# A change to a kernel

A Trainium2 kernel in Tile. Each change is traced through the code before it is run; then its result is given, and at the end why.

## The inputs

From the reference program:

~~~python
D_MODEL = 1024
BATCH = 1
SEQ = 1024
DEPTH = 2
GRID_W = 64
CTX_LEN = 256
HEAD_DIM = 64
ROPE_THETA = 10000.0
NORM_EPS = 1e-6
Q_BLOCK = 128
D_FF = 4 * D_MODEL
N_MOD = 6
MIX_HALF = D_MODEL // 2
GLA_HEADS = 4
GLA_DV = MIX_HALF // GLA_HEADS
GLA_DK = GLA_DV // 2
GLA_RANK = 16
GLA_NORMALIZER = 16.0
GLA_CHUNK = 64
GLA_QK = GLA_HEADS * GLA_DK
GLA_V = GLA_HEADS * GLA_DV
GQA_HEADS = MIX_HALF // HEAD_DIM
GQA_KV_HEADS = 2
HY_CH = MIX_HALF
HY_ORDER = 2
HY_SHORT = 3
HY_BANDS = 16
HY_EMB = 2 * HY_BANDS + 1
HY_FFN = 64
HY_TARGET = 1e-2
HY_FAST_PCT = 0.3
HY_SLOW_PCT = 1.5
HY_COLS = (HY_ORDER + 1) * HY_CH
DIFF_HEADS = MIX_HALF // (2 * HEAD_DIM)
DIFF_QK = DIFF_HEADS * 2 * HEAD_DIM
DIFF_V = DIFF_HEADS * 2 * HEAD_DIM
EVEN_COLS = 2 * GLA_QK + 2 * GLA_V + 2 * GLA_RANK + (GQA_HEADS + 2 * GQA_KV_HEADS) * HEAD_DIM
EVEN_MIX = GLA_V + GQA_HEADS * HEAD_DIM
ODD_COLS = HY_COLS + 2 * DIFF_QK + DIFF_V
ODD_MIX = HY_CH + DIFF_V
~~~

The reference program's inputs, by name, type and shape:

~~~text
x: float32 [1, 1024, 1024]
c: float32 [1, 1024]
ctx: float32 [1, 256, 1024]
c_ctx: float32 [1024]
w_ada: float32 [2, 1024, 6144]
b_ada: float32 [2, 6144]
norm_g: float32 [2, 4, 1024]
w_mlp_in: float32 [2, 1024, 4096]
w_mlp_out: float32 [2, 4096, 1024]
ev_w_in: float32 [1, 1024, 2336]
ev_w_lr: float32 [1, 2, 16, 256]
ev_b_lr: float32 [1, 2, 256]
ev_gla_g: float32 [1, 128]
ev_qk_g: float32 [1, 2, 64]
ev_w_out: float32 [1, 1024, 1024]
od_w_in: float32 [1, 1024, 3072]
od_conv_w: float32 [1, 3, 1536]
od_conv_b: float32 [1, 1536]
od_f_w1: float32 [1, 33, 64]
od_f_b1: float32 [1, 64]
od_f_w2: float32 [1, 64, 64]
od_f_b2: float32 [1, 64]
od_f_w3: float32 [1, 64, 2048]
od_hy_bias: float32 [1, 2, 512]
od_lam: float32 [1, 4, 64]
od_diff_g: float32 [1, 128]
od_w_out: float32 [1, 1024, 1024]
~~~

## The kernel

This version passes the check below. Parts that the changes do not touch are left out, as marked.

~~~python
from contextlib import ExitStack
import math
import concourse.bass as bass
import concourse.tile as tile
from concourse import mybir
from concourse._compat import with_exitstack
F32 = mybir.dt.float32
FR = mybir.dt.float32r
U32 = mybir.dt.uint32
ACTF = mybir.ActivationFunctionType
ALU = mybir.AluOpType
AX = mybir.AxisListType
PSUM = bass.MemoryType.PSUM
DRAM = bass.MemoryType.DRAM
D = 1024
# ... lines 16 to 18 left out
NC_T = 2
NX_T = 8
NT = NC_T + NX_T
# ... lines 22 to 26 left out
def f(ap):
    return ap.bitcast(F32)
def setup(g, stack, tc, ins):
# ... lines 30 to 34 left out
    g.small = stack.enter_context(tc.tile_pool(name="small", bufs=4))
    g.dram = stack.enter_context(tc.tile_pool(name="dscr", bufs=1, space=DRAM))
# ... lines 37 to 53 left out
    nc.scalar.activation(e, cc, ACTF.Exp, scale=-1.0)
    nc.vector.tensor_scalar(e, e, 1.0, None, op0=ALU.add)
    nc.vector.reciprocal(e, e)
    nc.vector.tensor_tensor(g.sc, cc.rearrange("p s k -> p k s"), e.rearrange("p s k -> p k s"), op=ALU.mult)
def banks(g, st, name, **bufs):
    g.ps = st.enter_context(g.tc.tile_pool(name=name, bufs=1, space=PSUM, reuse_waits="tile"))
    g.ps_bufs = bufs
def psa(g, shape, dt=F32, name="pa", tag="tr"):
    return g.ps.tile(shape, dt, name=name, tag=tag, bufs=g.ps_bufs[tag])
def psb(g, name="pb"):
    return psa(g, [128, 1024], name=name, tag="pb")
def split(g, hi, lo, src):
    g.nc.scalar.activation(hi, src, ACTF.Copy)
    g.nc.vector.tensor_tensor(lo, src, f(hi), op=ALU.subtract)
def mm3(g, out, terms):
    nc = g.nc
    n = len(terms)
    for i, (ah, al, bh, bl) in enumerate(terms):
# ... lines 72 to 74 left out
def rstd(g, ss, n, dim):
    nc = g.nc
    t = g.small.tile([128, 4, n], F32, name="rs_t", tag=f"rs{n}")
    v, y, a, r = t[:, 0, :], t[:, 1, :], t[:, 2, :], t[:, 3, :]
    nc.vector.tensor_scalar(v, ss, 1.0 / dim, EPS, op0=ALU.mult, op1=ALU.add)
    nc.scalar.activation(y, v, ACTF.Ln)
    nc.scalar.activation(y, y, ACTF.Exp, scale=-0.5)
    nc.vector.scalar_tensor_tensor(a, v, -0.5, y, op0=ALU.mult, op1=ALU.mult)
    nc.vector.tensor_tensor(a, a, y, op=ALU.mult)
    nc.vector.scalar_tensor_tensor(r, a, 1.5, y, op0=ALU.add, op1=ALU.mult)
    return r
MODS = {2: ("G", 1), 3: ("B", None), 4: ("A", 2), 5: ("G", 3), 0: ("B", None), 1: ("A", 0)}
def pipelined(items):
    live = []
    items = iter(items)
    while True:
        item = next(items, None)
        if item is not None:
            live.append([list(item), ()])
        if not live:
            return
        for it in reversed(live):
            it[1] = it[0].pop(0)(*it[1])
        live = [it for it in live if it[0]]
        yield
def mod_rows(g, pool, layer, j, ps, n, tag="ada_row"):
    nc = g.nc
    kind, grow = MODS[j]
    b = pool.tile([2, D], F32, name="ada_b", tag=tag, bufs=3)
    nc.sync.dma_start(out=b[0:n], in_=g.i["b_ada"][layer:layer + 1, j * D:(j + 1) * D].partition_broadcast(n))
    r = pool.tile([2, D], F32, name="ada_r", tag=tag, bufs=3)
    nc.vector.tensor_tensor(r[0:n], ps[0:n], b[0:n], op=ALU.add)
    if grow is not None:
        gr = pool.tile([2, D], F32, name="ada_g", tag=tag, bufs=3)
        nc.sync.dma_start(out=gr[0:n], in_=g.i["norm_g"][layer, grow:grow + 1, :].partition_broadcast(n))
        if kind == "A":
            nc.vector.scalar_tensor_tensor(r[0:n], r[0:n], 1.0, gr[0:n], op0=ALU.add, op1=ALU.mult)
        else:
            nc.vector.tensor_tensor(r[0:n], r[0:n], gr[0:n], op=ALU.mult)
    if kind == "G":
        m = g.dram.tile([n, D], F32, name=f"mods{layer}{j}")
        nc.sync.dma_start(out=m, in_=r[0:n])
        g.mods[layer, j] = m
        return
    ps = psa(g, [128, KT, 2], name="ada_t", tag="pb")
    for k in range(KT):
        nc.tensor.transpose(ps[:, k, 0:n], r[0:n, k * 128:(k + 1) * 128], g.ident[0:n, 0:n])
    c = g.const.tile([128, KT, 2], F32, name=f"cols{layer}{j}")
    nc.scalar.copy(c[:, :, 0:n], ps[:, :, 0:n])
    g.cols_of[layer, j] = c
def w_ada(g, layer, j, kt):
    return g.i["w_ada"][layer, kt * 128:(kt + 1) * 128, j * D:(j + 1) * D]
def ada_first(g, pool):
    nc = g.nc
    for j in (1, 0):
        ps = psb(g, "ada_ps")
        for kt in range(KT):
            w = g.wt.tile([128, D], F32, name="w_ada", tag=("whi", "wlo")[kt % 2])
# ... lines 133 to 136 left out
        mod_rows(g, pool, 0, j, ps, 2, "tmp")
def ada_rest(g, pool, chunks, bufs=3):
    nc = g.nc
    for layer, j in chunks:
        n = 2 if layer == 0 or j < 2 else 1
        acc = [pool.tile([128, D], F32, name="ada_acc", tag="ada_acc", bufs=2) for _ in range(n)]
        for kt in range(KT):
            w = pool.tile([128, D], F32, name="w_ada", tag="w_ada", bufs=bufs)
            nc.sync.dma_start(out=w, in_=w_ada(g, layer, j, kt))
            for s in range(n):
                if kt == 0:
                    nc.vector.tensor_scalar(acc[s], w, g.sc[:, 0, s:s + 1], None, op0=ALU.mult)
                else:
                    nc.vector.scalar_tensor_tensor(acc[s], w, g.sc[:, kt, s:s + 1], acc[s], op0=ALU.mult, op1=ALU.add)
            yield
        ps = psb(g, "ada_ps")
        for s in range(n):
            hi = pool.tile([128, D], FR, name="ada_hi", tag="ada_hi")
            lo = pool.tile([128, D], FR, name="ada_lo", tag="ada_lo")
            nc.scalar.activation(hi, acc[s], ACTF.Copy)
            nc.gpsimd.tensor_tensor(lo, acc[s], f(hi), op=ALU.subtract)
            for h in range(2):
                sl = slice(h * 512, h * 512 + 512)
                for w, x in enumerate((hi, lo)):
                    nc.tensor.matmul(ps[0:n, sl], g.cols[:, s, 0:n], x[:, sl],
                                     start=(s == 0 and w == 0), stop=(s == n - 1 and w == 1))
        mod_rows(g, pool, layer, j, ps, n)
        yield
def mod(g, pool, layer, j, streams, name="mod", **kw):
    out = []
    for s in streams:
        o = pool.tile([128, D], F32, name=name, **kw)
        g.nc.sync.dma_start(out=o, in_=g.mods[layer, j][s:s + 1, :].partition_broadcast(128))
        out.append(o)
    return out
def weave(main, *others):
    due = [0.0] * len(others)
    for _ in main:
        for i, (gen, rate) in enumerate(others):
            due[i] += rate
            while due[i] >= 1.0:
                due[i] -= 1.0
                next(gen, None)
# ... lines 180 to 190 stand in the diff
        self.x = []
        for i in range(2):
            hi = pool.tile([128, KT, 512], FR, name="ftx_hi", tag="ftx_hi", bufs=2)
            lo = pool.tile([128, KT, 512], FR, name="ftx_lo", tag="ftx_lo", bufs=2)
            self.x.append((hi, lo))
    def dst(self, t, k0, nk):
        if t < NC_T:
            sl = slice(t * 128, t * 128 + 128)
            return self.c[:, k0:k0 + nk, 0, sl], self.c[:, k0:k0 + nk, 1, sl]
        hi, lo = self.x[(t - NC_T) // 4]
        sl = slice((t - NC_T) % 4 * 128, (t - NC_T) % 4 * 128 + 128)
        return hi[:, k0:k0 + nk, sl], lo[:, k0:k0 + nk, sl]
    def lhs(self, t, kt):
        if t < NC_T:
            sl = slice(t * 128, t * 128 + 128)
            return self.c[:, kt, 0, sl], self.c[:, kt, 1, sl]
        hi, lo = self.x[(t - NC_T) // 4]
        sl = slice((t - NC_T) % 4 * 128, (t - NC_T) % 4 * 128 + 128)
        return hi[:, kt, sl], lo[:, kt, sl]
def to_feat(g, ft, t, src, k0=0, nk=KT):
    nc = g.nc
    for q in range(0, nk, 4):
        ps = psa(g, [128, 4, 128], name="tr_ps")
        for k in range(4):
            nc.tensor.transpose(ps[:, k, :], src[:, (q + k) * 128:(q + k + 1) * 128], g.ident)
        hi, lo = ft.dst(t, k0 + q, 4)
        split(g, hi, lo, ps)
def to_feat_mod(g, pool, ft, t, h, layer, j, bufs=2):
    nc = g.nc
    s = 1 if t < NC_T else 0
    a, b = g.cols_of[layer, j + 1], g.cols_of[layer, j]
    for q in range(0, KT, 4):
        ps = psa(g, [128, 4, 128], name="tr_ps")
        for k in range(4):
            nc.tensor.transpose(ps[:, k, :], h[:, (q + k) * 128:(q + k + 1) * 128], g.ident)
        hi, lo = ft.dst(t, q, 4)
        m = pool.tile([128, 4, 128], F32, name="tfm", tag="tfm", bufs=bufs)
        for k in range(4):
            ak, bk = a[:, q + k, s:s + 1], b[:, q + k, s:s + 1]
            if k % 2:
                nc.scalar.activation(m[:, k, :], ps[:, k, :], ACTF.Identity, bias=bk, scale=ak)
            else:
                nc.vector.tensor_scalar(m[:, k, :], ps[:, k, :], ak, bk, op0=ALU.mult, op1=ALU.add)
        split(g, hi, lo, m)
def w_tiles(g, w, pieces, n):
    nc = g.nc
    out = []
    for k2 in range(KT // 2):
# ... lines 239 to 245 left out
        hi = g.wt.tile([128, 2, n], FR, name="w_hi", tag="whi")
        lo = g.wt.tile([128, 2, n], FR, name="w_lo", tag="wlo")
        split(g, hi, lo, raw)
        for k in range(2):
            out.append((hi[:, k, :], lo[:, k, :]))
    return out
def start(t, stages):
    return (lambda: stages[0](t),) + stages[1:]
def proj(g, ft, w, blocks):
    wts = {}
    lag = max(len(b[2]) for b in blocks)
    def product(i, n, t):
        if i not in wts:
            wts[i] = w_tiles(g, w, blocks[i][0], n)
        ps = psa(g, [128, 512], name="pj_ps", tag="ac")
        mm3(g, ps[:, 0:n], [ft.lhs(t, kt) + wts[i][kt] for kt in range(KT)])
        return t, ps[:, 0:n]
    for i, (pieces, tiles, before, after) in enumerate(blocks):
        n = sum(p[1] for p in pieces)
        for t in tiles:
            first = before or (lambda t: (t,),) * lag
            mm = (lambda t, i=i, n=n: product(i, n, t),)
            yield start(t, first + mm + after)
def x_rows(ap, t):
# ... lines 270 to 272 left out
    if t < NC_T:
        return c[t * 128:(t + 1) * 128, :]
    return x[(t - NC_T) * 128:(t - NC_T + 1) * 128, :]
# ... lines 276 to 280 left out
def in_proj0(g, ftp):
    nc = g.nc
    src = (g.i["ctx"][0], g.i["x"][0])
    g.p0 = [g.dram.tile([128, GQA_Q], F32, name=f"p0_{t}") for t in range(NT)]
    g.gq = [g.dram.tile([128, 8, 128], F32, name=f"gq_{t}") for t in range(NT)]
    g.gk = g.dram.tile([128, 4, NT * 128], F32, name="gk")
    g.gv = g.dram.tile([128, NT, 256], F32, name="gv")
    w = g.i["ev_w_in"][0]
    ft = FeatT(g, ftp, True)
    with ExitStack() as st:
        stg = st.enter_context(g.tc.tile_pool(name="ip_stg", bufs=3, reuse_waits="tile"))
        pr = st.enter_context(g.tc.tile_pool(name="ip_pr", bufs=1, reuse_waits="tile"))
        gq = pr.tile([128, 64], F32, name="gq_gq")
        gk = pr.tile([128, 64], F32, name="gq_gk")
        nc.sync.dma_start(out=gq, in_=g.i["ev_qk_g"][0, 0:1, :].partition_broadcast(128))
        nc.sync.dma_start(out=gk, in_=g.i["ev_qk_g"][0, 1:2, :].partition_broadcast(128))
        tabs = rope_tables(g, pr, "tq")
        def head_prep(src, nh, t, gain):
            r = head_rstd(g, pr, src, nh, 64)
            nc.vector.tensor_tensor(src, src, r.unsqueeze(2).to_broadcast([128, nh, 64]), op=ALU.mult)
            nc.gpsimd.tensor_tensor(src, src, gain.unsqueeze(1).to_broadcast([128, nh, 64]), op=ALU.mult)
            if t < NC_T:
                return src
            return rope(g, pr, src, nh, tabs[0][:, t - NC_T, :], tabs[1][:, t - NC_T, :])
        def keep(c0):
            def go(t, ps):
                st = stg.tile([128, 512], F32, name="stg", tag="stg")
                nc.scalar.copy(st, ps)
                nc.scalar.dma_start(out=g.p0[t][:, c0:c0 + 512], in_=st)
            return go,
        def prep_kv(t, ps):
# ... lines 312 to 314 left out
            vs = pr.tile([128, 2, 2, 64], FR, name="v_st", tag="v_st")
            split(g, vs[:, :, 0, :], vs[:, :, 1, :], st[:, 160:288].rearrange("p (h d) -> p h d", d=64))
            nc.sync.dma_start(out=g.gv[:, t, :], in_=f(vs).rearrange("p h w d -> p (h w d)"))
            o = head_prep(st[:, 32:160].rearrange("p (h d) -> p h d", d=64), 2, t, gk)
            ks = pr.tile([128, 2, 2, 2, 64], FR, name="k_st", tag="x_st", bufs=2)
            for h in range(2):
                split(g, ks[:, h, 0], ks[:, h, 1], o[:, h:h + 1, :].to_broadcast([128, 2, 64]))
            return t, ks
        def turn_kv(t, ks):
            ps = psa(g, [128, 4, 128], FR, name="kt_ps")
            to_heads(g, ps, lambda i: ks[:, i // 2, i % 2].rearrange("p a d -> p (a d)"), 4)
            kT = pr.tile([128, 4, 128], FR, name="kT", tag="x_T")
            nc.scalar.copy(kT, ps)
            nc.scalar.dma_start(out=g.gk[:, :, t * 128:(t + 1) * 128], in_=f(kT))
        def prep_q(t, ps):
# ... lines 330 to 332 left out
            qs = pr.tile([128, 8, 2, 64], FR, name="q_st", tag="x_st", bufs=2)
            split(g, qs[:, :, 0, :], qs[:, :, 1, :], o)
# ... lines 335 to 343 left out
        with g.tc.tile_pool(name="ip0", bufs=1, reuse_waits="tile") as p0:
            ada_first(g, p0)
            def norm(t):
                x_t = p0.tile([128, D], F32, name="x_in", tag="x_in", bufs=3)
# ... lines 348 to 351 left out
            def turn(t, h):
                to_feat_mod(g, pr, ft, t, h, 0, 0)
                return t,
# ... lines 355 to 359 left out
        bg = st.enter_context(g.tc.tile_pool(name="ip_bg", bufs=1, reuse_waits="tile"))
        weave(pipelined(items), (ada_rest(g, bg, [(0, j) for j in (2, 3, 4, 5)] + [(1, 1), (1, 0)]), 1.35))
# ... lines 362 to 381 left out
def head_rstd(g, pool, src, nh, dim):
# ... lines 383 to 385 left out
    ss = g.small.tile([128, nh], F32, name="hr_ss", tag=f"hr_ss{nh}")
    nc.vector.tensor_reduce(ss, sq, axis=AX.X, op=ALU.add)
# ... lines 388 to 411 left out
def gqa(g, y_put):
    nc = g.nc
    with ExitStack() as st:
# ... lines 415 to 417 left out
        pr = st.enter_context(g.tc.tile_pool(name="gq_pr", bufs=2))
# ... lines 419 to 502 left out
def gla(g, st, y_put):
    nc = g.nc
    cs = st.enter_context(g.tc.tile_pool(name="gl_c", bufs=1, reuse_waits="tile"))
    wk = st.enter_context(g.tc.tile_pool(name="gl_w", bufs=2, reuse_waits="tile"))
# ... lines 507 to 522 left out
    for i in range(2):
        lrT.append(cs.tile([33, 128], F32, name=f"lrT{i}"))
        nc.vector.memset(lrT[i][32:33, :], 1.0)
        qblk.append(cs.tile([128, 4, 2, 128], F32, name=f"qblk{i}"))
        vblk.append(cs.tile([128, 4, 2, 128], F32, name=f"vblk{i}"))
        ab.append(cs.tile([128, 4, 2, 128], F32, name=f"ab{i}"))
# ... lines 529 to 533 left out
    def gate(src):
# ... lines 535 to 543 left out
    def decay(t, b, p, lr):
# ... lines 545 to 550 left out
        nc.scalar.activation(la, gk, ACTF.Abs)
        nc.scalar.activation(la, la, ACTF.Exp, scale=-1.0)
        nc.scalar.activation(la, la, ACTF.Ln, bias=1.0)
        nc.vector.scalar_tensor_tensor(la, gk, 0.0, la, op0=ALU.min, op1=ALU.subtract)
        return t, b, p, la
    def weights(t, b, p, la):
        la4 = gate(la)
        bps = psa(g, [128, 512], name="b_ps", tag="ac")
        eps = psa(g, [128, 512], name="e_ps", tag="ac")
        for z in range(2):
            nc.tensor.matmul(gate(bps)[:, :, z, :], tri[:, z, :], la4[:, :, z, :], start=True, stop=True)
            nc.tensor.matmul(gate(eps)[:, :, z, :], tri[:, 2 + z, :], la4[:, :, z, :], start=True, stop=True)
# ... lines 563 to 565 left out
        nc.scalar.activation(eb, bps, ACTF.Exp)
        nc.scalar.activation(ei, bps, ACTF.Exp, scale=-1.0)
        nc.scalar.activation(ee, eps, ACTF.Exp)
# ... lines 569 to 571 left out
        nc.vector.tensor_tensor(gate(qi), gate(eb), q4.unsqueeze(2).to_broadcast([128, 4, 2, 64]), op=ALU.mult)
        kb = k4.unsqueeze(2).to_broadcast([128, 4, 2, 64])
        nc.vector.tensor_tensor(gate(ei), gate(ei), kb, op=ALU.mult)
        nc.gpsimd.tensor_tensor(gate(ee), gate(ee), kb, op=ALU.mult)
        return t, b, eb, ei, ee, qi
    def turn(t, b, eb, ei, ee, qi):
        v = wk.tile([128, 4, 128], F32, name="gl_v", tag="gl_v", bufs=3)
        nc.sync.dma_start(out=v, in_=vcols(t))
        qps = psa(g, [128, 4, 128], name="qT_ps")
        for h in range(4):
            nc.tensor.transpose(qps[:, h, :], qi[:, h * 128:(h + 1) * 128], g.ident)
        qinT[t] = cs.tile([128, 4, 128], F32, name=f"qinT{t}")
        nc.scalar.copy(qinT[t], qps)
        nc.scalar.copy(qblk[b][0:64, :, 0, :], qps[0:64])
        nc.vector.tensor_copy(qblk[b][64:128, :, 1, :], qps[64:128])
        kps = psa(g, [128, 4, 128], name="kT_ps")
        for h in range(4):
            nc.tensor.transpose(kps[:, h, :], ei[:, h * 128:(h + 1) * 128], g.ident)
        kinT = wk.tile([128, 4, 128], F32, name="gl_kinT", tag="gl_kinT")
        nc.scalar.copy(kinT, kps)
        tps = psa(g, [128, 4, 128], name="eT_ps")
        for h in range(4):
            nc.tensor.transpose(tps[:, h, :], eb[:, h * 128:(h + 1) * 128], g.ident)
        nc.vector.tensor_copy(dec[0:64, t], tps[0:64, :, 63:128:64])
        nc.vector.tensor_copy(dec[64:128, t], tps[64:128, :, 0:128:64])
        return t, b, ee, kinT, v
    def inner(t, b, ee, kinT, v):
# ... lines 599 to 606 left out
        nc.gpsimd.tensor_tensor(aT, ab[b][:, :, 0, :], ab[b][:, :, 1, :], op=ALU.add)
        return t, b, ee, v, aT
    def fwd_next(t, c):
        if c == 0:
            return slot[t], 1
        return (slot[t + 1], 0) if t + 1 < NT else None
    def bwd_next(t, c):
        if c == 1:
            return slot[t], 0
        if t == 0:
            return slot[NT - 1], 1
        return None if t == NC_T else (slot[t - 1], 1)
    def states(t, b, ee, v, aT):
# ... lines 620 to 626 left out
        nc.scalar.activation(o_in[t], ops, ACTF.Copy, scale=0.125)
        for c in (1, 0):
# ... lines 629 to 632 left out
            if nx:
                for h in range(4):
                    nc.vector.scalar_tensor_tensor(
                        nx[0][64:128, nx[1], h, :], slot[t][64:128, c, h, :], dec[64:128, t, h, c:c + 1],
                        kv[64:128, h, c, :], op0=ALU.mult, op1=ALU.add)
    def forward(t):
        for c in range(2):
            nx = fwd_next(t, c)
            if nx:
                for h in range(4):
                    d = nx[0][0:64, nx[1], h, :]
                    nc.vector.scalar_tensor_tensor(
                        d, slot[t][0:64, c, h, :], dec[0:64, t, h, c:c + 1], d, op0=ALU.mult, op1=ALU.add)
# ... lines 646 to 650 left out
        nc.scalar.activation(sgf, sgf, ACTF.Exp, scale=-1.0)
        nc.scalar.activation(sgf, sgf, ACTF.Ln, bias=1.0)
        nc.scalar.activation(sgf, sgf, ACTF.Exp, scale=-1.0)
# ... lines 654 to 656 left out
    def outer(t, sg):
# ... lines 658 to 661 left out
        for c in range(2):
            rows = slice(c * 64, c * 64 + 64)
            nc.vector.scalar_tensor_tensor(o[rows], ops[rows, :, c, :], 0.125, o_in[t][rows], op0=ALU.mult, op1=ALU.add)
        return t, sg, o
    def norm(t, sg, o):
        r = head_rstd(g, wk, o, 4, 128)
        for h in range(4):
            nc.vector.scalar_tensor_tensor(sg[:, h, :], o[:, h, :], r[:, h:h + 1], sg[:, h, :],
                                           op0=ALU.mult, op1=ALU.mult)
        y_put(t, 0, sg.rearrange("p h e -> p (h e)"))
    nc.vector.memset(slot[0][0:64, 0], 0.0)
    nc.vector.memset(slot[NC_T - 1][64:128, 1], 0.0)
    yield
    order = list(reversed(range(NC_T))) + list(reversed(range(NC_T, NT)))
# ... lines 676 to 688 stand in the diff
def y_stages(g, pool, ft, y_of):
    def load(t):
        y = pool.tile([128, D], F32, name="y_in", tag="tmp", bufs=4)
        y_of(t, y)
        return t, y
    def turn(t, y):
        to_feat(g, ft, t, y)
        return t,
    return load, turn
def out_proj(g, w, ft, tiles, pool, load, x_src, gates, after):
    nc = g.nc
    wts = []
    def product(t):
        if not wts:
            for kt in range(KT):
                raw = g.raw.tile([128, D], F32, name="wo_raw", tag="raw")
                nc.sync.dma_start(out=raw, in_=w[kt * 128:(kt + 1) * 128, :])
                hi = pool.tile([128, D], FR, name=f"wo_hi{kt}")
                lo = pool.tile([128, D], FR, name=f"wo_lo{kt}")
                split(g, hi, lo, raw)
                wts.append((hi, lo))
        ps = psb(g, "op_ps")
        for c in range(2):
            cs = slice(c * 512, c * 512 + 512)
            mm3(g, ps[:, cs], [ft.lhs(t, kt) + tuple(x[:, cs] for x in wts[kt]) for kt in range(KT)])
        return t, ps
    def residual(t, ps):
# ... lines 716 to 725 stand in the diff
    NB = DFF // 256
    acc = {t: pool.tile([128, D], F32, name=f"acc{t}") for t in range(NC_T, NT)}
    cacc = [psb(g, "cacc") for _ in range(NC_T)] if has_ctx else None
# ... lines 729 to 735 stand in the diff
            fi = 2 * b + i
            for dst in (up, dn):
                raw = g.raw.tile([128, KT, 128], F32, name="w_raw", tag="raw")
                if dst is up:
                    src = w1[:, fi * 128:(fi + 1) * 128].rearrange("(k p) c -> p k c", p=128)
                else:
                    src = w2[fi * 128:(fi + 1) * 128, :].rearrange("p (k c) -> p k c", c=128)
                nc.sync.dma_start(out=raw, in_=src)
                hi = g.wt.tile([128, KT, 128], FR, name="w_hi", tag="whi")
                lo = g.wt.tile([128, KT, 128], FR, name="w_lo", tag="wlo")
                split(g, hi, lo, raw)
                dst.append((hi, lo))
        wts[b] = up, [tuple(x.rearrange("p k c -> p (k c)") for x in d) for d in dn]
    def up(b, gr, i):
        h1, l1 = wts[b][0][i]
        ps = psa(g, [128, 512], name="up_ps", tag="ac")
        r = pool.tile([128, 512], F32, name="up_r", tag="up_r", bufs=2)
        hi = pool.tile([128, 512], FR, name="hid_hi", tag="hid_hi", bufs=4)
        lo = pool.tile([128, 512], FR, name="hid_lo", tag="hid_lo", bufs=4)
        if gr == "c":
            n = 256
            for kt in range(KT):
                nc.tensor.matmul(ps, h1[:, kt, :], ft.c[:, kt].rearrange("p a t -> p (a t)"),
                                 start=(kt == 0), stop=False)
                nc.tensor.matmul(ps[:, 0:256], l1[:, kt, :], ft.c[:, kt, 0, :], start=False, stop=(kt == KT - 1))
            nc.scalar.copy(r[:, 0:n], ps[:, 256:512])
            nc.vector.tensor_tensor(r[:, 0:n], ps[:, 0:256], r[:, 0:n], op=ALU.add)
            nc.vector.tensor_scalar(r[:, 0:n], r[:, 0:n], 0.0, None, op0=ALU.max)
        else:
            n = 512
            xh, xl = ft.x[gr]
            mm3(g, ps, [(h1[:, kt, :], l1[:, kt, :], xh[:, kt, :], xl[:, kt, :]) for kt in range(KT)])
            nc.scalar.activation(r, ps, ACTF.Relu)
        nc.scalar.activation(hi[:, 0:n], r[:, 0:n], ACTF.Square)
# ... lines 770 to 772 left out
    def down(b, gr, hid):
        last = b == NB - 1
        for i in range(NC_T if gr == "c" else 4):
            sl = slice(i * 128, i * 128 + 128)
            t = i if gr == "c" else NC_T + gr * 4 + i
            wide = cacc[i] if gr == "c" else None if has_ctx else psb(g, "dn_ps")
            for c in range(2):
                cs = slice(c * 512, c * 512 + 512)
                ps = psa(g, [128, 512], name="dn_ps") if wide is None else wide[:, cs]
                for k, ((hi, lo), (h2, l2)) in enumerate(zip(hid, wts[b][1])):
                    first = k == 0 and (gr != "c" or b == 0)
                    end = k == 1 and (gr != "c" or last)
# ... lines 785 to 787 left out
                if wide is None:
                    a = acc[t][:, cs]
                    if b == 0:
                        nc.scalar.copy(a, ps)
                    else:
                        nc.vector.tensor_tensor(a, ps, a, op=ALU.add)
            if wide is not None and gr != "c":
                if b == 0:
# ... lines 796 to 818 stand in the diff
    for b, gr in steps:
        if gr == groups[-1] and b + 1 < NB:
            weights(b + 1)
        hid = [up(b, gr, i) for i in range(2)]
        if prev:
# ... lines 824 to 835 stand in the diff
    with g.tc.tile_pool(name="op", bufs=1, reuse_waits="tile") as pool:
        gates = mod(g, pool, 0, 2, (0, 1), "gate", tag="gate", bufs=2)
        def norm(t, x_t, tmp):
            nc.sync.dma_start(out=x1.t[t], in_=x_t)
            pre_norm(g, x_t, tmp)
            return t, tmp
# ... lines 842 to 857 stand in the diff
        with g.tc.tile_pool(name="ip_pr1", bufs=1, reuse_waits="tile") as pr:
            tabs = rope_tables(g, pr, "tx")
            def roped(t, ps):
                s = stg.tile([128, 8, 64], F32, name="stg", tag="stg")
                nc.scalar.copy(s.rearrange("p h d -> p (h d)"), ps)
                if t < NC_T:
                    return s
                return rope(g, pr, s, 8, tabs[0][:, t - NC_T, :], tabs[1][:, t - NC_T, :])
            def prep_q(t, ps):
                o = roped(t, ps)
                qs = pr.tile([128, 2, 8, 64], FR, name="dq_s", tag="x_st", bufs=2)
                split(g, qs[:, 0], qs[:, 1], o)
                return t, qs
            def turn_q(t, qs):
                qT = pr.tile([128, 4, 2, 128], FR, name="dq_T", tag="dq_T")
# ... lines 873 to 876 left out
                qg, t0 = (t - NC_T) // 4, (t - NC_T) % 4 * 128
                nc.scalar.dma_start(out=g.dq[:, qg, :, :, t0:t0 + 128].rearrange("p h w t -> p (h w) t"),
                                    in_=f(qT).rearrange("p h w t -> p (h w) t"))
            def prep_k(t, ps):
                o = roped(t, ps)
                ks = pr.tile([128, 8, 2, 64], FR, name="dk_s", tag="x_st", bufs=2)
                split(g, ks[:, :, 0, :], ks[:, :, 1, :], o)
                return t, ks
            def turn_k(t, ks):
                kT = pr.tile([128, 8, 128], FR, name="dk_T", tag="dq_T")
                for q in range(2):
                    ps = psa(g, [128, 4, 128], FR, name="dk_ps")
# ... lines 889 to 900 stand in the diff
        for j in range(3):
            nc.sync.dma_start(out=cw[:, :, j], in_=g.i["od_conv_w"][0, j].rearrange("(k p) -> p k", p=128))
        nc.sync.dma_start(out=cw[:, :, 3], in_=g.i["od_conv_b"][0].rearrange("(k p) -> p k", p=128))
        bg = ada_rest(g, st.enter_context(g.tc.tile_pool(name="ip_bg1", bufs=1, reuse_waits="tile")),
                      [(1, j) for j in (2, 3, 4, 5)], 2)
        for j in range(3):
            wt = w_tiles(g, w, [(j * 512, 512)], 512)
            cvs = []
            for i in range(4):
# ... lines 910 to 912 left out
                for gr in range(2):
                    ps = psa(g, [128, 512], name="hy_ps", tag="ac")
                    xh, xl = ft.x[gr]
                    mm3(g, ps, [(wt[kt][0][:, i * 128:(i + 1) * 128], wt[kt][1][:, i * 128:(i + 1) * 128],
                                 xh[:, kt, :], xl[:, kt, :]) for kt in range(KT)])
                    nc.scalar.copy(u[:, 1 + gr * 512:513 + gr * 512], ps)
                cv = cvp.tile([128, 1024], F32, name="hy_cv", tag="hy_cv", bufs=5)
                c = j * 4 + i
                nc.scalar.activation(cv, u[:, 1:1025], ACTF.Identity, bias=cw[:, c, 3:4], scale=cw[:, c, 1:2])
                nc.vector.scalar_tensor_tensor(cv, u[:, 0:1024], cw[:, c, 0:1], cv, op0=ALU.mult, op1=ALU.add)
                nc.vector.scalar_tensor_tensor(cv, u[:, 2:1026], cw[:, c, 2:3], cv, op0=ALU.mult, op1=ALU.add)
                cvs.append(cv)
# ... lines 925 to 933 left out
def hy_hidden(g):
    nc = g.nc
    g.hid_d = g.dram.tile([128, 1024], F32, name="hid_d")
# ... lines 937 to 939 left out
    with g.tc.tile_pool(name="hyh", bufs=1, reuse_waits="tile") as p:
# ... lines 941 to 951 left out
        def sine(dst, ps, b, n):
# ... lines 953 to 956 left out
            nc.vector.tensor_scalar(a, ps, b, None, op0=ALU.add)
            nc.vector.tensor_scalar(k, a, 1.0 / two_pi, 12582912.0, op0=ALU.mult, op1=ALU.add)
            nc.vector.tensor_scalar(k, k, 12582912.0, None, op0=ALU.subtract)
            nc.vector.scalar_tensor_tensor(a, k, -c1, a, op0=ALU.mult, op1=ALU.add)
            nc.vector.scalar_tensor_tensor(a, k, -c2, a, op0=ALU.mult, op1=ALU.add)
            nc.vector.tensor_scalar(a, a, 3.1415925, -3.1415925, op0=ALU.min, op1=ALU.max)
            g.last_sin = nc.scalar.activation(dst, a, ACTF.Sin)
# ... lines 964 to 976 left out
        g.tc.add_manual_dep(pre.ins if hasattr(pre, "ins") else pre, getattr(g.last_sin, "ins", g.last_sin).name,
                            mybir.DependencyInfo(mybir.DependencyClass.NoSync, mybir.DependencyReason.DATA),
                            reason="the table set stays loaded after the last sine")
        nc.sync.dma_start(out=g.hid_d, in_=h2)
def split_dram(g, pool, src, n, name):
    d = g.dram.tile([128, n, 2, 128], F32, name=name)
    for b in range(0, n, 4):
# ... lines 984 to 986 left out
        split(g, hl[:, :, 0, :], hl[:, :, 1, :], raw)
        g.nc.sync.dma_start(out=d[:, b:b + 4], in_=f(hl))
    return d
def const_split(g, pool, src, shape, name):
    raw = pool.tile(shape, F32, name=f"{name}_raw", tag="cs_raw")
    g.nc.sync.dma_start(out=raw, in_=src)
    hi = pool.tile(shape, FR, name=f"{name}_hi")
    lo = pool.tile(shape, FR, name=f"{name}_lo")
    split(g, hi, lo, raw)
    return hi, lo
class Spectra:
# ... lines 998 to 1017 left out
    def tile(self, name, dt=F32, bufs=2):
        return self.pool.tile([128, HY], dt, name=name, tag=name, bufs=bufs)
    def load(self, gi):
# ... lines 1021 to 1023 left out
        hi, lo = self.tile("hy_bh", FR), self.tile("hy_bl", FR)
        split(g, hi, lo, bt)
        return hi, lo
    def group(self, mat, hl):
        ps = psa(self.g, [128, HY], name="sp_ps", tag="hy")
# ... lines 1029 to 1034 left out
def hy_filters(g, pool):
    nc = g.nc
    g.hk = [g.dram.tile([GB, 128, HY], F32, name=f"hk{o}") for o in range(2)]
# ... lines 1038 to 1046 left out
    nc.scalar.activation(hlo, h2, ACTF.Copy)
    nc.scalar.activation(hid[0:64], h2[0:64], ACTF.Copy)
# ... lines 1049 to 1051 left out
    def taps_first(o):
# ... lines 1053 to 1058 left out
        split(g, w3a, w3b, raw)
        bias = pool.tile([1, HY], F32, name="hy_bias", tag="hy_bias")
        nc.sync.dma_start(out=bias, in_=g.i["od_hy_bias"][0, o:o + 1, :])
        def taps(t2, d):
# ... lines 1063 to 1069 left out
            if t2 == 0 and d == 0:
                nc.vector.tensor_tensor(h[0:1, :], h[0:1, :], bias, op=ALU.add)
            hi, lo = sp.tile(f"hy_hh{d}", FR), sp.tile(f"hy_hl{d}", FR)
            split(g, hi, lo, h)
# ... lines 1074 to 1082 left out
        return pipelined((lambda t2=t2: taps2(t2), first) for t2 in (0, 4, 1, 7, 2, 6, 3, 5))
    def second(o):
# ... lines 1085 to 1087 left out
        def keep(gi, mat, hl):
            k = sp.tile("hy_k")
            nc.scalar.copy(k, sp.group(mat, hl))
            nc.scalar.dma_start(out=g.hk[o][gi], in_=k)
        return pipelined((lambda gi=gi: load(gi), keep) for gi in range(GB))
    yield from taps_first(0)
    one = taps_first(1)
    for n, _ in enumerate(second(0)):
# ... lines 1096 to 1100 left out
def hy_conv(g, pool):
    nc = g.nc
    g.hy = g.dram.tile([1024, HY], F32, name="hy")
# ... lines 1104 to 1118 left out
    def product(gi, ka, kb, m, mi, hl):
        ps = sp.group(m, hl)
        xs = sp.tile("hy_xs", bufs=1)
        nc.scalar.activation(xs[0:64], ps[64:128], ACTF.Copy, scale=-1.0)
        nc.scalar.activation(xs[64:128], ps[0:64], ACTF.Copy)
        nc.vector.tensor_tensor(ka, ps, ka, op=ALU.mult)
        nc.gpsimd.tensor_tensor(xs, xs, kb, op=ALU.mult)
        nc.gpsimd.tensor_tensor(ka, ka, xs, op=ALU.add)
        yh, yl = sp.tile("hy_yh", FR), sp.tile("hy_yl", FR)
        split(g, yh, yl, ka)
# ... lines 1129 to 1133 left out
    def split_z(t2, z):
        zh, zl = sp.tile("hy_yh", FR), sp.tile("hy_yl", FR)
        split(g, zh, zl, z)
# ... lines 1137 to 1143 left out
    def split_e(t2, z):
        es = []
        for c in range(2):
            eh, el = sp.tile("hy_bh", FR), sp.tile("hy_bl", FR)
            split(g, eh, el, sp.a[:, c, t2, :])
            cs = slice(c * 128, c * 128 + 128)
            es.append((g1[0][:, cs], g1[1][:, cs], eh, el))
        return t2, z, es
    def inverse(t2, z, es):
        ps = psa(g, [128, HY], name="y_ps", tag="hy")
        mm3(g, ps, es)
        nc.vector.tensor_tensor(z, ps, z, op=ALU.mult)
        return t2, z
    def keep(t2, z):
        nc.sync.dma_start(out=rows(g.hy, t2), in_=z)
    yield from pipelined((lambda t2=t2: load_z(0, t2), split_z, first) for t2 in range(8))
    for o in range(2):
        yield from pipelined((lambda gi=gi, o=o: load(o, gi), product, back) for gi in range(GB))
        end = (split_z, first) if o == 0 else (keep,)
        yield from pipelined((lambda t2=t2, o=o: load_z(1 + o, t2), split_e, inverse) + end for t2 in range(8))
LAM_INIT = 0.8 - 0.6 * math.exp(-0.3 * 1)
def diff_attn(g, st, y_put):
    nc = g.nc
    tb = st.enter_context(g.tc.tile_pool(name="df_tb", bufs=1, reuse_waits="tile"))
    kv = st.enter_context(g.tc.tile_pool(name="df_kv", bufs=2, reuse_waits="tile"))
    pr = st.enter_context(g.tc.tile_pool(name="df_pr", bufs=1, reuse_waits="tile"))
# ... lines 1170 to 1178 left out
    for i in range(2):
        nc.vector.tensor_tensor(lp[:, 2 * i], lp[:, 2 * i], lp[:, 2 * i + 1], op=ALU.mult)
        nc.vector.tensor_reduce(lm[:, i:i + 1], lp[:, 2 * i], axis=AX.X, op=ALU.add)
    nc.scalar.activation(lm[:, 0:2], lm[:, 0:2], ACTF.Exp)
    nc.vector.tensor_tensor(lm[:, 2:3], lm[:, 1:2], lm[:, 0:1], op=ALU.subtract)
    nc.vector.tensor_scalar(lm[:, 2:3], lm[:, 2:3], -LAM_INIT, None, op0=ALU.add)
    nlam = lm[:, 2:3]
    heads, qTs, state = {}, {}, {}
    def load(h):
# ... lines 1188 to 1194 stand in the diff
        q = kv.tile([128, 2, 2, 512], FR, name="dqT", tag="dqT")
        for c in range(2):
            src = g.dq[c * 64:c * 64 + 64, qg, h].rearrange("d w t -> d (w t)")
            nc.sync.dma_start(out=f(q[:, c]).rearrange("p w t -> p (w t)"),
                              in_=src.unsqueeze(0).to_broadcast([2, 64, 1024]))
        qTs[u] = q
    def score(u, i):
        h, qg = u
        if i == 0:
            state[u] = (g.small.tile([128, 4, 2, 2], F32, name="df_l", tag="df_l"), [],
                        g.small.tile([128, 4, 4], F32, name="df_r", tag="df_r"))
        l, ps, r = state[u]
        p = []
        for c in range(2):
            qs = [qTs[u][:, c, w, i * 128:(i + 1) * 128] for w in range(2)]
            sc, sx = scores(g, qs, (heads[h][0][:, c, :],) * 2, True)
            a = pr.tile([128, NT * 128], F32, name="df_pp", tag="df_pp", bufs=8) if c == 0 else \
                pr.tile([128, NT * 128], F32, name="df_p1", tag="df_p1", bufs=1)
            softmax_parts(g, a, l[:, i, c, :], sc, sx, neg)
            p.append(a)
        nc.vector.tensor_tensor(r[:, i, 0:2], l[:, i, :, 0], l[:, i, :, 1], op=ALU.add)
        nc.vector.reciprocal(r[:, i, 2:4], r[:, i, 0:2])
        nc.vector.scalar_tensor_tensor(r[:, i, 3:4], r[:, i, 3:4], nlam, r[:, i, 0:1], op0=ALU.mult, op1=ALU.mult)
        nc.vector.scalar_tensor_tensor(p[0], p[1], r[:, i, 3:4], p[0], op0=ALU.mult, op1=ALU.add)
        ps.append(p[0])
    outs = {}
    def front(u, kt):
        a = state[u][1]
        ps = psa(g, [128, 4, 128], name="pt_ps")
        for i in range(4):
            nc.tensor.transpose(ps[:, i, :], a[i][:, kt * 128:(kt + 1) * 128], g.ident)
        hi = pr.tile([128, 512], FR, name="pt_hi", tag="pt_hi", bufs=2)
        lo = pr.tile([128, 512], FR, name="pt_lo", tag="pt_lo", bufs=2)
        split(g, hi, lo, ps.rearrange("p a b -> p (a b)"))
        return u, kt, hi, lo
    def back(u, kt, hi, lo):
# ... lines 1231 to 1236 left out
        nc.tensor.matmul(o_ps, v[:, kt, 0, :], lo, start=False, stop=(kt == NT - 1))
        return u,
    def out(u):
        o_sb = pr.tile([128, 512], F32, name="o_sb", tag="o_sb")
        nc.scalar.copy(o_sb, outs.pop(u))
        return u, o_sb
    def finish(u, o_sb):
        h, qg = u
        r = state.pop(u)[2]
        ps = psa(g, [128, 4, 128], name="ot_ps")
        for i in range(4):
            nc.tensor.transpose(ps[:, i, :], o_sb[:, i * 128:(i + 1) * 128], g.ident)
        o = pr.tile([128, 4, 128], F32, name="df_o", tag="df_o")
        for i in range(4):
            nc.scalar.activation(o[:, i, :], ps[:, i, :], ACTF.Copy, scale=r[:, i, 2:3])
        rr = head_rstd(g, pr, o, 4, 128)
        for i in range(4):
            nc.vector.scalar_tensor_tensor(o[:, i, :], o[:, i, :], rr[:, i:i + 1], gain, op0=ALU.mult, op1=ALU.mult)
            y_put(NC_T + qg * 4 + i, h * 128, o[:, i, :])
# ... lines 1256 to 1262 left out
    def ksteps():
        for n, u in enumerate(units):
# ... lines 1265 to 1270 left out
            for kt in range(NT):
                if nxt and kt % 2 == 0 and kt < 8:
                    score(nxt, kt // 2)
                yield (lambda u=u, kt=kt: front(u, kt), back) + ((out, finish) if kt == NT - 1 else ())
    yield from pipelined(ksteps())
def layer1_tail(g, y_of, ft, wt, x2, sink):
    nc = g.nc
    x3 = Scratch(g, "x3")
    tiles = range(NC_T, NT)
    with g.tc.tile_pool(name="op1", bufs=1, reuse_waits="tile") as pool:
        gates = mod(g, pool, 1, 2, (0,), "gate")
        def norm(t, x_t, tmp):
            nc.sync.dma_start(out=x3.t[t], in_=x_t)
            pre_norm(g, x_t, tmp)
            return t, tmp
        out_proj(g, g.i["od_w_out"][0], ft, tiles, pool, y_stages(g, pool, ft, y_of), x2, gates,
# ... lines 1287 to 1293 stand in the diff
    setup(g, ctx, tc, ins)
    def dense(n):
        st = ExitStack()
        banks(g, st, f"ps_d{n}", tr=2, ac=2, pb=2)
        g.raw = st.enter_context(tc.tile_pool(name=f"raw{n}", bufs=2 if n == 0 else 3, reuse_waits="tile"))
        ftp = st.enter_context(tc.tile_pool(name=f"ft{n}", bufs=1, reuse_waits="tile"))
        def wt():
            return st.enter_context(tc.tile_pool(name=f"wt{n}", bufs=5, reuse_waits="tile"))
        return st, ftp, wt
    st, ftp, wt = dense(0)
    with st:
        g.wt = wt()
        hy_hidden(g)
        in_proj0(g, ftp)
    yd = [g.dram.tile([128, D], F32, name=f"yd_{t}") for t in range(NT)]
    def put(dst, off):
        def go(t, c0, cols):
            tc.nc.sync.dma_start(out=dst[t][:, off + c0:off + c0 + cols.shape[-1]], in_=cols)
        return go
    gqa(g, put(yd, 512))
    with ExitStack() as st:
        banks(g, st, "ps_gl", tr=2, ac=2, pb=2)
        run(gla(g, st, put(yd, 0)))
    with ExitStack() as st:
        banks(g, st, "ps_hf", tp=2, hy=4, pb=1)
        run(hy_filters(g, st.enter_context(tc.tile_pool(name="hf", bufs=1, reuse_waits="tile"))))
    x2 = Scratch(g, "x2")
# ... lines 1321 to 1333 stand in the diff
        banks(g, st, "ps_d", tr=2, o=1, sc=1, pb=1, hy=2)
        conv = hy_conv(g, st.enter_context(tc.tile_pool(name="hcv", bufs=1, reuse_waits="tile")))
        weave(diff_attn(g, st, put(y1d, 0)), (conv, 0.85))
    st, ftp, wt = dense(2)
    def y1_load(t, d):
# ... lines 1339 to 1346 stand in the diff
def _consts():
    import numpy as np
    f4 = np.float32
    c = {"k_ident": np.eye(128, dtype=f4)}
    t = np.arange(1024)
    inv = (f4(10000.0) ** (-np.arange(16, dtype=f4) / f4(16))).astype(f4)
    ang = np.concatenate([(t // 64).astype(f4)[:, None] * inv, (t % 64).astype(f4)[:, None] * inv], -1)
    c["k_cos"] = np.repeat(np.cos(ang).astype(f4), 2, axis=1)
# ... lines 1355 to 1405 left out
def kernel(**inputs):
# ... lines 1407 to 1413 left out
    for n, a in vals.items():
        arrays[f"in_{n}"] = a
        aps[n] = nc.dram_tensor(f"in_{n}", a.shape, mybir.dt.from_np(a.dtype), kind="ExternalInput").ap()
    out = nc.dram_tensor("out_x", (1, 1024, D), F32, kind="ExternalOutput").ap()
# ... lines 1418 to 1421 left out
~~~

## The check

Each version is built for the chip and then run in the instruction-level simulator with its race detector on. The run must end, and the outputs must be finite and agree with the reference within bounds. A version can fail by a data race, a semaphore race, a deadlock, NaN or inf, wrong values, a read of memory that it has not written, or a refusal by the build. The simulator fills memory that was never written with NaN and refuses most reads of bytes that still belong to an earlier tile. Tile gives a tile its slot at its first write; tiles of one tag take their slots in the order in which the code first writes them, while other ready work may be reordered; a deadlock over slots is found when the kernel is built.

## Change 1, to the kernel above

~~~diff
--- before.py
+++ after.py
@@ -180,11 +180,15 @@
     for gen, _ in others:
         for _ in gen:
             pass
-def pre_norm(g, x_t, h):
+def pre_norm(g, x_t, h, act=False):
     nc = g.nc
     ss = g.small.tile([128, 1], F32, name="pn_ss", tag="pn_ss")
     nc.scalar.activation(h, x_t, ACTF.Square, accum_out=ss)
-    nc.vector.tensor_scalar(h, x_t, rstd(g, ss, 1, D), None, op0=ALU.mult)
+    r = rstd(g, ss, 1, D)
+    if act:
+        nc.scalar.activation(h, x_t, ACTF.Copy, scale=r)
+    else:
+        nc.vector.tensor_scalar(h, x_t, r, None, op0=ALU.mult)
 class FeatT:
     def __init__(self, g, pool, ctx_on):
         self.c = pool.tile([128, KT, 2, 256], FR, name="ftc", tag="ftc") if ctx_on else None
@@ -676,13 +680,17 @@
     yield from pipelined((lambda t=t, n=n: load(t, n % 2), decay, weights, turn, inner, states)
                          for n, t in enumerate(order))
     yield from pipelined((lambda t=t: forward(t), outer, norm) for t in range(NT))
-def post_norm(g, y, x_t, gate, tmp, junk, n):
-    nc = g.nc
-    ss = g.small.tile([128, 1], F32, name="po_ss", tag="po_ss")
-    nc.scalar.activation(junk, y, ACTF.Square, accum_out=ss)
-    r = rstd(g, ss, 1, D)
+def post_norm(g, y, x_t, gate, tmp, junk, pool=True):
+    nc = g.nc
+    ss = g.small.tile([128, 3], F32, name="po_ss", tag="po_ss")
+    w = junk.shape[-1]
+    for i in range(D // w):
+        nc.scalar.activation(junk, y[:, i * w:(i + 1) * w], ACTF.Square, accum_out=ss[:, i:i + 1])
+    if w < D:
+        nc.vector.tensor_tensor(ss[:, 2:3], ss[:, 0:1], ss[:, 1:2], op=ALU.add)
+    r = rstd(g, ss[:, 2:3] if w < D else ss[:, 0:1], 1, D)
     nc.vector.scalar_tensor_tensor(tmp, y, r, gate, op0=ALU.mult, op1=ALU.mult)
-    (nc.vector if n % 2 else nc.gpsimd).tensor_tensor(x_t, x_t, tmp, op=ALU.add)
+    (nc.gpsimd if pool else nc.vector).tensor_tensor(x_t, x_t, tmp, op=ALU.add)
 def run(gen):
     for _ in gen:
         pass
@@ -716,10 +724,10 @@
         x_t = pool.tile([128, D], F32, name="x_in", tag="x_in", bufs=3)
         nc.sync.dma_start(out=x_t, in_=x_rows(x_src, t))
         tmp = pool.tile([128, D], F32, name="po_t", tag="tmp", bufs=4)
-        post_norm(g, ps, x_t, gates[1 if t < NC_T else 0], tmp, tmp, t)
+        post_norm(g, ps, x_t, gates[1 if t < NC_T else 0], tmp, tmp, t % 2 == 0)
         return t, x_t, tmp
     run(pipelined(start(t, load + (product, residual) + after) for t in tiles))
-def mlp(g, layer, ft, has_ctx, pool, x_src, after):
+def mlp(g, layer, ft, has_ctx, pool, x_src):
     nc = g.nc
     w1 = g.i["w_mlp_in"][layer]
     w2 = g.i["w_mlp_out"][layer]
@@ -729,7 +737,6 @@
     groups = (["c"] if has_ctx else []) + [0, 1]
     wts = {}
     gates = []
-    tail = []
     def weights(b):
         up, dn = [], []
         for i in range(2):
@@ -796,23 +803,19 @@
                     nc.scalar.copy(acc[t], wide)
                 else:
                     nc.vector.tensor_tensor(acc[t], wide, acc[t], op=ALU.add)
-            if last:
-                stages = (lambda t, y=cacc[i] if gr == "c" else acc[t]: residual(t, y),) + after(pool)
-                tail.append([list(start(t, stages)), ()])
-                advance()
-    def residual(t, y):
+    def residual(t):
         if not gates:
             gates.extend(mod(g, pool, layer, 5, range(1 + has_ctx), name="gate", tag="gate", bufs=2))
         x_t = g.raw.tile([128, D], F32, name="x_in", tag="raw")
         nc.sync.dma_start(out=x_t, in_=x_rows(x_src, t))
-        tmp = pool.tile([128, D], F32, name="po_t", tag="ctmp", bufs=2)
-        free = tmp if t < NC_T else y
-        post_norm(g, y, x_t, gates[1 if t < NC_T else 0], free, tmp, t)
+        if t < NC_T:
+            y = cacc[t]
+            free = junk = pool.tile([128, D], F32, name="po_t", tag="ctmp", bufs=2)
+        else:
+            y = free = acc[t]
+            junk = pool.tile([128, 512], F32, name="po_j", tag="up_r", bufs=2)
+        post_norm(g, y, x_t, gates[1 if t < NC_T else 0], free, junk)
         return t, x_t, free
-    def advance():
-        for it in tail:
-            it[1] = it[0].pop(0)(*it[1])
-        tail[:] = [it for it in tail if it[0]]
     steps = [(b, gr) for b in range(NB) for gr in groups]
     weights(0)
     prev = None
@@ -824,12 +827,11 @@
             down(*prev)
         prev = (b, gr, hid)
     down(*prev)
-    while tail:
-        advance()
+    return residual
 class Scratch:
     def __init__(self, g, name):
         self.t = [g.dram.tile([128, D], F32, name=f"{name}_{t}") for t in range(NT)]
-def layer0_tail(g, y_of, ft, wt, sink):
+def layer0_tail(g, y_of, ft, wt, st):
     nc = g.nc
     x1 = Scratch(g, "x1")
     src = (g.i["ctx"][0], g.i["x"][0])
@@ -842,16 +844,25 @@
         out_proj(g, g.i["ev_w_out"][0], ft, range(NT), pool, y_stages(g, pool, ft, y_of), src, gates,
                  (norm, lambda t, h: to_feat_mod(g, pool, ft, t, h, 0, 3)))
     g.wt = wt()
-    with g.tc.tile_pool(name="mlp", bufs=1, reuse_waits="tile") as pool:
-        mlp(g, 0, ft, True, pool, x1, sink)
+    pool = st.enter_context(g.tc.tile_pool(name="mlp", bufs=1, reuse_waits="tile"))
+    return pool, mlp(g, 0, ft, True, pool, x1)
 HY = 512
 GB = 16
+def in_proj1_v(g, ft, pool, before):
+    nc = g.nc
+    g.dv = g.dram.tile([128, 4, NT, 2, 128], F32, name="dv")
+    def keep(t, ps):
+        hi = pool.tile([128, 512], FR, name="dv_hi", tag="hid_hi", bufs=4)
+        lo = pool.tile([128, 512], FR, name="dv_lo", tag="hid_lo", bufs=4)
+        split(g, hi, lo, ps)
+        for w, x in enumerate((hi, lo)):
+            nc.sync.dma_start(out=g.dv[:, :, t, w, :], in_=f(x).rearrange("p (h e) -> p h e", h=4))
+    run(pipelined(proj(g, ft, g.i["od_w_in"][0], [([(2560, 512)], range(NT), before, (keep,))])))
 def in_proj1(g, ft):
     nc = g.nc
     w = g.i["od_w_in"][0]
     g.dq = g.dram.tile([128, 2, 4, 2, 512], F32, name="dq")
     g.dk = g.dram.tile([128, 8, NT * 128], F32, name="dk")
-    g.dv = g.dram.tile([128, 4, NT, 256], F32, name="dv")
     g.hv = [g.dram.tile([1024, HY], F32, name=f"hv{j}") for j in range(3)]
     with ExitStack() as st:
         stg = st.enter_context(g.tc.tile_pool(name="ip_stg", bufs=3, reuse_waits="tile"))
@@ -889,12 +900,7 @@
                     to_heads(g, ps, lambda i: ks[:, q * 4 + i].rearrange("p a d -> p (a d)"), 4)
                     nc.scalar.copy(kT[:, q * 4:q * 4 + 4, :], ps)
                 nc.scalar.dma_start(out=g.dk[:, :, t * 128:(t + 1) * 128], in_=f(kT))
-            def keep_v(t, ps):
-                vs = pr.tile([128, 4, 2, 128], FR, name="dv_s", tag="dv_s")
-                split(g, vs[:, :, 0, :], vs[:, :, 1, :], ps.rearrange("p (h e) -> p h e", h=4))
-                nc.sync.dma_start(out=g.dv[:, :, t, :], in_=f(vs).rearrange("p h w e -> p h (w e)"))
             run(pipelined(proj(g, ft, w, [([(2048, 512)], range(NT), (), (prep_k, turn_k)),
-                                          ([(2560, 512)], range(NT), (), (keep_v,)),
                                           ([(1536, 512)], range(NC_T, NT), (), (prep_q, turn_q))])))
         cvp = st.enter_context(g.tc.tile_pool(name="ip_cv", bufs=1, reuse_waits="tile"))
         cw = cvp.tile([128, 12, 4], F32, name="cw")
@@ -1188,7 +1194,7 @@
         k = kv.tile([128, 2, NT * 128], FR, name="dkT", tag="dkT")
         nc.sync.dma_start(out=f(k), in_=g.dk[:, 2 * h:2 * h + 2, :])
         v = kv.tile([128, NT, 2, 128], FR, name="dvT", tag="dvT")
-        nc.sync.dma_start(out=f(v).rearrange("p t w e -> p t (w e)"), in_=g.dv[:, h])
+        nc.sync.dma_start(out=f(v).rearrange("p t w e -> p t (w e)"), in_=g.dv[:, h].rearrange("p t w e -> p t (w e)"))
         heads[h] = k, v
     def load_q(u):
         h, qg = u
@@ -1287,7 +1293,8 @@
                  (norm, lambda t, h: to_feat_mod(g, pool, ft, t, h, 1, 3)))
     g.wt = wt()
     with g.tc.tile_pool(name="mlp1", bufs=1, reuse_waits="tile") as pool:
-        mlp(g, 1, ft, False, pool, x3, sink)
+        residual = mlp(g, 1, ft, False, pool, x3)
+        run(pipelined(start(t, (residual, sink)) for t in tiles))
 @with_exitstack
 def tile_kernel(ctx, tc, ins, out):
     g = Ctx()
@@ -1321,13 +1328,16 @@
     st, ftp, wt = dense(1)
     with st:
         ft = FeatT(g, ftp, True)
-        def next_layer(pool):
+        with ExitStack() as s2:
+            pool, residual = layer0_tail(g, lambda t, d: tc.nc.sync.dma_start(out=d, in_=yd[t]), ft, wt, s2)
             def norm(t, x_t, free):
                 tc.nc.sync.dma_start(out=x2.t[t], in_=x_t)
-                pre_norm(g, x_t, free)
+                pre_norm(g, x_t, free, True)
                 return t, free
-            return norm, lambda t, h: to_feat_mod(g, pool, ft, t, h, 1, 0, 1)
-        layer0_tail(g, lambda t, d: tc.nc.sync.dma_start(out=d, in_=yd[t]), ft, wt, next_layer)
+            def turn(t, h):
+                to_feat_mod(g, pool, ft, t, h, 1, 0, 1)
+                return t,
+            in_proj1_v(g, ft, pool, (residual, norm, turn))
         in_proj1(g, ft)
     y1d = [g.dram.tile([128, HY], F32, name=f"y1d_{t}") for t in range(NT)]
     with ExitStack() as st:
@@ -1339,8 +1349,8 @@
         tc.nc.sync.dma_start(out=d[:, 0:512], in_=g.hy[(t - NC_T) * 128:(t - NC_T + 1) * 128, :])
         tc.nc.sync.dma_start(out=d[:, 512:1024], in_=y1d[t])
     with st:
-        layer1_tail(g, y1_load, FeatT(g, ftp, False), wt, x2, lambda pool: (
-            lambda t, x_t, free: tc.nc.sync.dma_start(out=out[0, (t - NC_T) * 128:(t - NC_T + 1) * 128, :], in_=x_t),))
+        layer1_tail(g, y1_load, FeatT(g, ftp, False), wt, x2, lambda t, x_t, free:
+                    tc.nc.sync.dma_start(out=out[0, (t - NC_T) * 128:(t - NC_T + 1) * 128, :], in_=x_t))
 _INS = ["x", "c", "ctx", "c_ctx", "w_ada", "b_ada", "norm_g", "w_mlp_in", "w_mlp_out", "ev_w_in", "ev_w_lr", "ev_b_lr",
         "ev_gla_g", "ev_qk_g", "ev_w_out", "od_w_in", "od_conv_w", "od_conv_b", "od_f_w1", "od_f_b1", "od_f_w2",
         "od_f_b2", "od_f_w3", "od_hy_bias", "od_lam", "od_diff_g", "od_w_out"]
~~~

### Trace

1. The diff, hunk by hunk.
 - `pre_norm` gains `act`; when set, the last multiply is a ScalarE Copy with `scale=r`.
 - `post_norm` takes the width from `junk.shape[-1]`, `po_ss` becomes [128, 3], and a flag chooses GpSimd or VectorE.
 - `out_proj` passes `t % 2 == 0` for that flag.
 - `mlp` loses `after`, `tail` and `advance`, and returns `residual(t)`; `junk` for image tiles is a [128, 512] tile of tag `up_r`.
 - `layer0_tail` keeps the `mlp` pool open on a passed stack and returns it.
 - `in_proj1_v` is new: stages residual, norm, turn, product, keep; tags `hid_hi`, `hid_lo`; `g.dv` is now [128, 4, NT, 2, 128].
 - `in_proj1` loses `keep_v` and its block; `diff_attn` reads the 5-D `g.dv`.
 - `layer1_tail` runs `(residual, sink)` in a pipeline; `tile_kernel` is rewired.

2. `pre_norm`. `nc.scalar.activation(h, x_t, ACTF.Copy, scale=r)`: `r` is `t[:, 3, :]` with n=1, a [128, 1] fp32 SBUF operand. The Trainium skill's ScalarE page allows scale as a per-partition pointer operand. `finish` uses the same form. `h` has just received the Square, on the same engine; both accesses lie in one Tile-tracked tile, so the write order is kept by Tile's dependencies. Legal.

3. `post_norm`, full width (out_proj and t = 0, 1 of the MLP). w = 1024, `D // w` = 1, one Square into `ss[:, 0:1]`, and rstd takes `ss[:, 0:1]`. Columns 1 and 2 stay unwritten; does anything read them? The add stands under `if w < D`, and the conditional picks column 0. No unwritten read.

4. `post_norm`, half width. w = 512, i = 0 squares columns 0..511 into `ss[:, 0:1]`, i = 1 squares 512..1023 into `ss[:, 1:2]`; VectorE adds both into column 2, which rstd reads. The sum is over 1024 elements and `dim` is D, so the mean is right. `tmp` is `acc[t]` itself: `scalar_tensor_tensor(tmp, y, r, gate)` with identical in and out addresses, elementwise. Both Squares precede it as readers of `y`, a tracked WAR. Then `x_t += tmp` on GpSimd, both in SBUF. For t < 2, `y` is PSUM `cacc[t]` but GpSimd reads `tmp`, a `ctmp` SBUF tile, so GpSimd never touches PSUM. VectorE takes one PSUM tensor input (`y`); `gate` is SBUF.

5. `out_proj` flag: t even used GpSimd before (`n % 2` false), and `t % 2 == 0` gives True, hence GpSimd. Same choice for every t.

6. `mlp`. Removed with `tail`: no explicit wait, only interleaved calls. `last` still serves `end`. `residual` closes over `acc`, `cacc`, `gates` and `pool`. All downs are emitted before any residual, so `acc[t]` and `cacc[t]` are final by tracked RAW. `up_r` was [128, 512] F32 with 2 buffers, and `po_j` has the same shape.

7. PSUM with `cacc` held. Banks: tr 2, ac 2, pb 2 tiles of two banks each, 8 in all. `cacc` occupies both pb slots until residual(0) and residual(1). Does anything before those want pb? Up uses ac, down with `has_ctx` uses tr, turn uses tr, product uses ac. The next pb user is `ada_rest` inside `in_proj1`, emitted after both residuals have read. No cycle there.

8. Stage passing. `proj` builds `start(t, before + mm + after)`: residual(t) returns (t, x_t, free); norm returns (t, free); turn returns (t,); product returns (t, ps); keep is last, and its None is never unpacked. `lag` is 3 but unused, as `before` is non-empty. In `in_proj1` both remaining blocks have `()`, so lag is 0 as it was.

9. Order by hand. `pipelined` runs `reversed(live)`, newest first. Trip 0: residual 0. Trip 1: residual 1, norm 0. Trip 2: residual 2, norm 1, turn 0. Trip 3: residual 3, norm 2, turn 1, product 0. Trip 4: residual 4, norm 3, turn 2, product 1, keep 0. Last trips: product 9, then keep 9. Product t reads `ft.lhs(t)`, written by turn t one trip earlier.

10. The `raw` slots, three of them. Product 0 calls `w_tiles`, which walks four k2 steps; its raw allocation is left out, though the loading pattern elsewhere takes `g.raw`. At that point x_in 3 is live until norm 3, emitted in trip 4 after the raws. Could raw 2 or 3 wait for x_in 3 while norm 3 waits for them? Norm 3 needs x_in 3 and `acc[3]`, plus `pn_ss` and `rs1` slots. Residual 4 comes before it and takes `rs1`, but its statistics come from `acc[4]` only; its x_in 4, queued behind the raws, feeds only the GpSimd add. So norm 3 depends on no raw tile. The two other slots also let the raws turn over. The cycle does not exist.

11. `whi` and `wlo`, five each. The last MLP block takes four of each, and its two `dn` pairs are held until the final down, emitted earlier; `w_tiles` asks four of 2·512·4 = 4096 bytes, equal to [128, 8, 128] fp32. Fits and is released in order.

12. `ac`: product t+1 comes before keep t, so two are live; product t+2 waits on keep t, which needs only `hid_hi`/`hid_lo` slots (four each) that its own DMAs free. Closed.

13. `ft` rewritten. Turn t overwrites layer 0's MLP operands in `ft.c` and `ft.x`, the same tiles. All ups that read them are emitted before; Tile orders the write behind those reads. `g.cols_of[1, 1]` and `[1, 0]` were made in `in_proj0` from `g.const`, which outlives it.

14. `free` reuse: residual's GpSimd add reads it, then norm's Square overwrites it; a tracked WAR across engines. `ctmp` has two slots for exactly t = 0, 1. `gate` has 2 slots for two tiles, kept.

15. `g.dv`. Write: `g.dv[:, :, t, w, :]` is [128, 4, 128], against `f(x)` viewed as p h e, so column h·128+e goes to head h. Read: `g.dv[:, h]` is [128, NT, 2, 128], merged to [128, NT, 256], contiguous. Matches hi at w=0 and lo at w=1, as `back` uses `v[:, kt, 0, :]`.

16. Pools. `wt` enters `st` before `mlp` enters `s2`, and `s2` closes before `in_proj1`, so nesting is last-in first-out. No new tag is added, and `dv_s` is gone from `ip_pr1`, so space does not grow.

17. Layer 1: t = 2..9, `gates[0]` only, `cacc` never touched; sink takes (t, x_t, free) inside the open `mlp1`. In emission order at most two x_in of three are live.

18. Weighing. No fault follows from the printed lines. The riskiest new access is the sharing of `raw` between x_in 3 and the projection weights, closed because norm 3 depends on none of those weights. Next is `turn` overwriting `ft`, closed by emission after all ups. The forecast is a pass; the residue of doubt is the left-out allocation in `w_tiles`.

Verdict before the run: it passes the check (chance of passing: 83 in 100).

### Result

The version passed the check.

## Why change 1 passed

A near version produced NaN or inf:

~~~text
NonfiniteError: dk_16871 has 327680 nan elements, 100%
~~~

From that version to this one:

~~~diff
--- before.py
+++ after.py
@@ -901,5 +901,5 @@
                     nc.scalar.copy(kT[:, q * 4:q * 4 + 4, :], ps)
                 nc.scalar.dma_start(out=g.dk[:, :, t * 128:(t + 1) * 128], in_=f(kT))
-                run(pipelined(proj(g, ft, w, [([(2048, 512)], range(NT), (), (prep_k, turn_k)),
+            run(pipelined(proj(g, ft, w, [([(2048, 512)], range(NT), (), (prep_k, turn_k)),
                                           ([(1536, 512)], range(NC_T, NT), (), (prep_q, turn_q))])))
         cvp = st.enter_context(g.tc.tile_pool(name="ip_cv", bufs=1, reuse_waits="tile"))
~~~

The easiest place to break is the call that was edited when `keep_v` was removed. `run(pipelined(proj(g, ft, w, [([(2048, 512)], range(NT), (), (prep_k, turn_k)),` stands at the level of `def turn_k`, inside the `ip_pr1` block. It therefore executes once, and it is what drives `prep_k`, `turn_k`, `prep_q` and `turn_q`.

The near version differs only in the indentation of that line. At the depth of `nc.scalar.dma_start(out=g.dk[:, :, t * 128:(t + 1) * 128], in_=f(kT))` it becomes the last statement of `turn_k`. Only that `run` would ever call `turn_k`, so nothing starts it. Python accepts this, yet no key or query projection is emitted.

`g.dk` is then allocated but never written. In `diff_attn`, `g.dk[:, 2 * h:2 * h + 2, :]` reads 128 × 2 × 1280 = 327680 elements, exactly the message's count, and 100% are NaN. `g.dq` has its only printed writer in `turn_q`, so it would be unwritten too; the message does not name it.

The rule comes from the checker and the code: the simulator fills unwritten memory with NaN, and a nested body runs only when called.

On a chip. No chip run of this version is shown, and a pass in the simulator leaves that open.

The trace in hindsight. The forecast was right. Step 8 came nearest to the deciding place: it walks the stage tuples and notes the two remaining blocks in `in_proj1`. It does not ask whether the `run` that drives them still executes, nor who writes `g.dk` and `g.dq` after the edit; step 15 follows `g.dv` only. Step 10 rested on the left-out allocation in `w_tiles`, which it says openly. The pass settles, for the build and the simulator, its doubts about the `raw` slots in step 10, the `ac` slots in step 12 and the rewriting of `ft` in step 13.

To carry over. When an edit removes a nested stage function and alters the call that drives its siblings, check that the call still stands outside every nested body, and that each DRAM scratch read later keeps a writer that is really called.
